# A change to a kernel

A Trainium2 kernel in Tile. Each change is traced through the code before it is run; then its result is given, and at the end why.

## The inputs

From the reference program:

~~~python
D_MODEL = 1024
BATCH = 1
SEQ = 512
DEPTH = 2
CHUNK = 64
EPS = 1e-6
GMLP_BLOCK = 128
A_HEADS = 4
A_WIDTH = D_MODEL // 2
A_HEAD_DIM = A_WIDTH // A_HEADS
POOL_WINDOWS = (2, 4, 8, 16)
B_GROUPS = len(POOL_WINDOWS)
B_WIDTH = D_MODEL // 2
B_GROUP_DIM = B_WIDTH // B_GROUPS
AB_IN_WIDTH = 2 * A_WIDTH + B_WIDTH
AB_OUT_WIDTH = A_WIDTH + B_WIDTH
RWKV_HEAD_DIM = 64
RWKV_HEADS = D_MODEL // RWKV_HEAD_DIM
DECAY_RANK = max(32, round(1.8 * D_MODEL ** 0.5 / 32) * 32)
AAA_RANK = max(32, round(1.8 * D_MODEL ** 0.5 / 32) * 32)
MV_RANK = max(32, round(1.3 * D_MODEL ** 0.5 / 32) * 32)
GATE_RANK = max(32, round(0.6 * D_MODEL ** 0.8 / 32) * 32)
GN_EPS = 64e-5
FFN_HIDDEN = ((8 * D_MODEL // 3 + 255) // 256) * 256
N_EVEN = (DEPTH + 1) // 2
N_ODD = DEPTH // 2
DEPTH_2 = 1
D_MIX = D_MODEL
D_NSA = D_MIX // 2
D_CONV = D_MIX - D_NSA
HEAD_DIM = 64
N_HEADS = D_NSA // HEAD_DIM
N_KV = 2
REP = N_HEADS // N_KV
KV_W = N_KV * HEAD_DIM
N_GATES = 3 * N_HEADS
def setup_inputs(seed=0):
    out = dict(first_inputs(seed))
    for name, value in second_inputs(seed + 1).items():
        if name != "x":
            out[name + "_2"] = value
    return out
def setup_inputs(seed=0):
    import zlib
    import numpy as np
    out = dict(_drawn_inputs(seed))
    spreads = {}
    factors = {'sgu_gain': 3.825,
     'rwkv_w1': 8.0,
     'rwkv_w2': 8.0,
     'rwkv_ln_b': 4.003,
     'pe_cmp_k_2': 4.028,
     'rwkv_a0': 2.742,
     'rwkv_a1': 3.071,
     'rwkv_a2': 3.057,
     'rwkv_k_k': 3.025,
     'rwkv_ln_w': 2.761}
    for name, (base, spread) in spreads.items():
        noise = np.random.default_rng([zlib.crc32(name.encode()), seed]).standard_normal(out[name].shape)
        drawn = base * np.exp(spread * noise) if base else spread * noise
        out[name] = jnp.asarray(drawn.astype(out[name].dtype))
    for name, factor in factors.items():
        out[name] = (out[name] * factor).astype(out[name].dtype)
    return out
~~~

## The kernel

This version passes the check below. Parts that the changes do not touch are left out, as marked.

~~~python
import numpy as np
from contextlib import ExitStack
import concourse.bass as bass
import concourse.tile as tile
from concourse import mybir
from concourse._compat import with_exitstack
F32 = mybir.dt.float32
F32R = mybir.dt.float32r
AF = mybir.ActivationFunctionType
OP = mybir.AluOpType
PSUM = bass.MemoryType.PSUM
T = 512
D = 1024
KT = 8
# ... lines 15 to 29 left out
C_MASK, C_BLK, C_SEL, C_RST, NCST = 128, 256, 384, 512, 1024
def _pack(inp):
# ... lines 32 to 50 left out
    a["ro"] = _blocks(g["rwkv_w_o"][0])
    a["rw1"] = _ktiles(g["rwkv_w1"][0])
# ... lines 53 to 64 stand in the diff
    a["nq"] = blk[0:4]
    a["nkc"], a["nvc"], a["nks"], a["nkw"] = blk[4], blk[5], blk[6], blk[8]
    vg = np.concatenate([w[:, 896:1024], w[:, 1152:1304]], 1)
# ... lines 68 to 87 left out
    vecs = [("mix0", g["mix_norm"][0]), ("mix1", g["mix_norm"][1]), ("ffn0", g["ffn_norm"][0]),
# ... lines 89 to 105 left out
    pc = np.ones((128, 64), np.float32)
    for gi in range(4):
        win = 2 ** (gi + 1)
        pc[:, 16 * gi:16 * gi + win] = win / np.minimum(np.arange(win) + 1, win)
# ... lines 110 to 116 stand in the diff
    s = np.arange(1024)[None, :]
    a["selT"] = np.ascontiguousarray(np.arange(16)[:, None] == s // 64).astype(np.float32)
    return a
class Kernel:
    def __init__(self, ctx, tc, aps, dbg=None):
# ... lines 122 to 124 left out
        self.const = P("const")
        self.ring = P("ring")
        self.main = P("main")
        self.tmp = P("tmp")
        self.ps = P("ps", space=PSUM)
        self.drampool = P("drampool", space=bass.MemoryType.DRAM)
        self.plan = []
        self.n_load = self.n_split = self.n_get = 0
        self.loaded, self.splits = {}, {}
    NRAW, NSPL = 4, 2
# ... lines 135 to 158 stand in the diff
        self._ahead()
        r = self.splits.pop(self.n_get)
        self.n_get += 1
        return r
    def mm3(self, ps, w, x, start, stop, swap=False):
        mm = self.nc.tensor.matmul
        (wh, wl), (xh, xl) = w, x
        mm(ps, wh, xh, start=start, stop=False)
        mm(ps, wh, xl, start=False, stop=False)
        mm(ps, wl, xh, start=False, stop=stop)
    def psum(self, name="mm", bufs=4):
        return self.ps.tile([128, 512], F32, name=name, tag=name, bufs=bufs)
    def t512(self, name, bufs=2, pool=None):
        return (pool or self.tmp).tile([128, 512], F32, name=name, tag=name, bufs=bufs)
    def vec(self, name, i, n=1):
        v, o = VOFF[name]
        return self.vecs[v][:, o + i:o + i + n]
    def xtile(self, slot):
        return self.main.tile([128, 2, 512], F32R, name=f"X{slot}", tag=f"X{slot}")
    def xparts(self, x):
        return x[:, 0, :], x[:, 1, :]
    def split_scaled(self, src, g, slot):
        nc = self.nc
        x = self.xtile(slot)
        nc.scalar.activation(x[:, 0, :], src, AF.Copy, scale=g)
        nc.vector.scalar_tensor_tensor(x[:, 1, :], src, g, x[:, 0, :].bitcast(F32), OP.mult, OP.subtract)
        return x
    def split(self, src, slot):
        nc = self.nc
        x = self.xtile(slot)
# ... lines 189 to 219 stand in the diff
        c = src.shape[1]
        v = self.tmp.tile([128, 8], F32, name="v_" + name, tag="nv")
        r = self.tmp.tile([128, 8], F32, name="r_" + name, tag="nr", bufs=2)
        s = self.tmp.tile([128, 8], F32, name="s_" + name, tag="ns")
# ... lines 224 to 227 left out
        return r
    def stat_cols(self, i=0):
# ... lines 230 to 275 stand in the diff
        nc, a = self.nc, self.a
# ... lines 277 to 293 stand in the diff
            for k in range(KT):
                X.append(self.split_scaled(self.H[:, k, :], self.vec("mix0", k), k))
                self.stat_add(self.H[:, k, :])
            U = pool.tile([128, 4, 512], F32, name="U")
# ... lines 298 to 310 stand in the diff
                for i in range(2):
                    k = 2 * p + i
                    c = slice(i * 512, (i + 1) * 512)
# ... lines 314 to 323 stand in the diff
                nc.vector.scalar_tensor_tensor(V[:, j, :], V[:, j, :], vr[:, j:j + 1], sg, OP.mult, OP.mult)
            def ev_p(gi, ps):
                z = self.t512("z", 2, pool)
                nc.vector.tensor_tensor(z, ps, st["rb"], OP.mult)
# ... lines 328 to 333 left out
                nc.vector.tensor_tensor(cur[:, 0:s], cur[:, 0:s], pcnt[:, 16 * gi:16 * gi + s], OP.mult)
                pd = self.t512("pd", 2, pool)
                nc.vector.scalar_tensor_tensor(pd, cur, 1.0 / s, z, OP.mult, OP.subtract)
                po = self.psum("aux", 4)
# ... lines 338 to 362 stand in the diff
            self.add(a[f"fg{l}"][b])
            self.add(a[f"fu{l}"][b])
# ... lines 365 to 367 left out
    def ffn(self, l):
        nc = self.nc
        X = [self.split_scaled(self.H[:, k, :], self.vec(f"ffn{l}", k), k) for k in range(KT)]
        with self.tc.tile_pool(name=f"ffn{l}", bufs=1) as pool:
            Z = [pool.tile([128, 2, 512], F32R, name=f"Z{i}") for i in range(FT)]
            st = {}
            def ev(b, ps):
# ... lines 375 to 378 left out
                    nc.vector.tensor_tensor(t, ps, st["rb"], OP.mult)
# ... lines 380 to 389 left out
            def ev_d(b, ps):
                h = self.H[:, b, :]
                t = self.t512("t0", 3)
                nc.vector.tensor_tensor(t, ps, st["rb"], OP.mult)
                nc.vector.tensor_tensor(h, h, t, OP.add)
                self.stat_add(h)
                if l:
                    self.stat_add(h, self.vec("final", b), 1)
            self.linear(Z, FT, ev_d, 8)
            if l:
# ... lines 400 to 411 stand in the diff
        self.add(a["rg2"][0])
        self.add(a["rg2"][1])
        for b in range(8):
            self.add(a["ro"][b])
    def pump(self, n):
# ... lines 417 to 422 stand in the diff
        KAP = float(np.exp(-0.5))
        es = ExitStack()
# ... lines 425 to 436 stand in the diff
            nc.vector.scalar_tensor_tensor(hn[:, k, 1:513], self.H[:, k, :], self.vec("mix1", k), rb, OP.mult, OP.mult)
        Hs = dram.tile([128, KT, T], F32, name="Hs")
        nc.gpsimd.dma_start(Hs, self.H)
        def mix(i):
            X = []
            for k in range(KT):
                x = self.t512("t0", 3)
                m = self.vec("mu", 8 * i + k)
                nc.scalar.activation(x, hn[:, k, 1:513], AF.Copy, scale=omu[:, 8 * i + k:8 * i + k + 1])
                nc.vector.scalar_tensor_tensor(x, hn[:, k, 0:512], m, x, OP.mult, OP.add)
                xt = self.xtile(k)
                nc.scalar.copy(xt[:, 0, :], x)
                nc.gpsimd.tensor_tensor(xt[:, 1, :], x, xt[:, 0, :].bitcast(F32), OP.subtract)
                X.append(xt)
            return X
        AR = pool.tile([128, 8, 2, 8, 64], F32, name="AR")
        BK = pool.tile([128, 8, 8, 2, 64], F32, name="BK")
# ... lines 454 to 492 stand in the diff
        nc.scalar.copy(inv[:, 0, :], cr)
        nc.vector.tensor_tensor(inv[:, 1, :], cr, inv[:, 0, :].bitcast(F32), OP.subtract)
        MT = self.main.tile([128, 64, 64], F32, name="MT", tag="H")
# ... lines 496 to 515 stand in the diff
        def mab(b):
            ps = self.psum("aux", 4)
# ... lines 518 to 525 left out
            for e in range(2):
                q = 64 * e
                nc.scalar.copy(MT[q:q + 32, 8 * b:8 * b + 8, :], pv[q:q + 32])
                q += 32
                nc.scalar.copy(MT[q:q + 32, 8 * b:8 * b + 8, 0:32], pv[q:q + 32, :, 0:32])
# ... lines 531 to 545 stand in the diff
        Dm = pool.tile([128, 2, 32, 32], F32, name="Dm", tag="pt", bufs=2)
        Tm = pool.tile([128, 2, 32, 32], F32, name="Tm", tag="pt", bufs=2)
        from collections import deque
        self.bg = deque()
        do = self.bg.append
        for j in range(2):
            do(lambda j=j: nc.vector.transpose(Dm[:, j], MT[:, 32 * j:32 * j + 32, 0:32].rearrange("p l t -> p t l")))
        nc.gpsimd.memset(Tm, 0.0)
# ... lines 554 to 560 stand in the diff
            nc.vector.tensor_tensor(Tm[:, :, s + 1:, 0:s + 1], Tm[:, :, s + 1:, 0:s + 1], o, OP.add)
# ... lines 562 to 602 left out
        st = {}
# ... lines 604 to 616 left out
        def pre_t(c):
            st["BK", c] = X4(4 + c % 2, [128, 8, 128], "BKt")
            st["UV", c] = X4(6 + c % 2, [128, 16, 64], "UV")
            for g in range(2):
# ... lines 621 to 634 stand in the diff
            return st["M", c][h % 2][:, h // 2, :]
        heads = [(h, h // 2, h % 2, slice(64 * (h % 2), 64 * (h % 2) + 64)) for h in range(16)]
        def z2step(c):
            st["Z2"] = ps = self.psum("aux", 4)
# ... lines 639 to 672 left out
        def ystep(c):
# ... lines 674 to 676 left out
            for h, b, e, r in heads:
                mm(pv[r, b, :], st["UV", c][:, h, :], M(c, h)[:, 64:128], start=True, stop=c == 0)
# ... lines 679 to 745 stand in the diff
        def ev_o(b, ps):
            h = self.H[:, b, :]
# ... lines 748 to 751 left out
        self.const2 = self.ctx.enter_context(tc.tile_pool(name="const2", bufs=1))
        self.vecs["vec2"] = self.const2.tile(list(a["vec2"].shape), F32, name="vecs2")
# ... lines 754 to 760 left out
    def bridge(self):
        nc = self.nc
        small = lambda n: self.const2.tile([128, 8], F32, name=n)
        gg = small("gg")
        nc.vector.tensor_tensor(gg, self.vec("final", 0, 8), self.vec("npre", 0, 8), OP.mult)
        self.X = [self.split_scaled(self.H[:, k, :], gg[:, k:k + 1], k) for k in range(KT)]
# ... lines 767 to 775 left out
        self.rc = rc = small("rc")
        nc.vector.tensor_tensor(rc[:, 0:4], r1[:, 0:4], r2[:, 0:4], OP.mult)
        self.rb = self.spread(rc)
# ... lines 779 to 813 left out
    def nsa(self):
        nc, a, tc = self.nc, self.a, self.tc
        mm = nc.tensor.matmul
        X, rb, rc = self.X, self.rb, self.rc
# ... lines 818 to 826 left out
        for i in range(8):
            nc.gpsimd.dma_start(TB[16 * i:16 * i + 16],
                                bass.AP(tensor=self.wdram.tensor, offset=self.wdram.offset + 127 - 16 * i,
                                        ap=[[8191, 16], [1024, 8], [1, 512]]))
        XC = {}
        for w in range(2):
# ... lines 833 to 839 stand in the diff
                xf = pool.tile([128, 16, 2, 32], F32, name="xf", tag="P", bufs=2)
# ... lines 841 to 859 left out
        KS = pool.tile([128, 2, 2, 2, 512], F32R, name="KS")
        for br in range(2):
            def ev_k(ps, br=br):
                t = self.t512("t0", 3)
                nc.vector.tensor_tensor(t, ps, rb, OP.mult)
                for gi in range(2):
                    r, o = slice(64 * gi, 64 * gi + 64), slice(64 - 64 * gi, 128 - 64 * gi)
                    hi, lo = KS[:, br, gi, 0, :], KS[:, br, gi, 1, :]
# ... lines 868 to 872 left out
        VP = pool.tile([128, 2, 4, 2, 320], F32R, name="VP")
# ... lines 874 to 877 left out
        for n in (3, 3, 2):
            hi, lo = self.get()
            for i in range(n):
                c = slice(280 * i, 280 * i + 280)
                for j in range(4):
                    tk = slice(j * 128, (j + 1) * 128)
                    self.mm3(pv[j][:, 0:280], (X[k][:, 0, tk], X[k][:, 1, tk]), (hi[:, c], lo[:, c]), k == 0, k == 7)
                k += 1
        for j in range(4):
# ... lines 887 to 890 left out
            hi, lo = (VP[:, i, j, :, 64:320].rearrange("p b (g d) -> p b g d", g=2)[:, :, :, 0:64] for i in range(2))
            nc.scalar.copy(hi, t4)
            nc.vector.tensor_tensor(lo, t4, hi.bitcast(F32), OP.subtract)
        HT = []
        for w in range(2):
            ps = self.psum("aux", 4)
            for p in range(4):
                hi, lo = self.get()
                for i in range(4):
                    ki = 4 * p + i
                    c, x = slice(256 * i, 256 * i + 256), slice(64 * ki, 64 * ki + 64)
                    self.mm3(ps[:64, 0:256], (XC[w][:, 0, x], XC[w][:, 1, x]), (hi[:, c], lo[:, c]), ki == 0, ki == 15)
            h = self.t512("t0", 3)
            nc.scalar.activation(h[:64, 0:256], ps[:64, 0:256], AF.Gelu_apprx_tanh)
# ... lines 905 to 911 stand in the diff
        ps = self.psum("aux", 4)
        for i in range(2):
            mm(ps[:, 0:64], k2[:, i, :], HT[0][:, i, :], start=i == 0, stop=i == 1)
# ... lines 915 to 918 left out
        ps = self.psum("aux", 4)
        for gi in range(2):
# ... lines 921 to 924 left out
        for gi in range(2):
            for r in range(4):
                pp, e = divmod(r, 2)
                q, d = slice(32 * r, 32 * r + 32), slice(64 * e, 64 * e + 64)
                src = ps[q, 64 * gi:64 * gi + 64]
# ... lines 930 to 936 stand in the diff
        def ev_cv(b, ps):
            i, j = divmod(b, 3)
            t = self.t512("t0", 3)
            nc.vector.tensor_tensor(t, ps, rb, OP.mult)
            p = cx[i % 2]
            if j == 0:
                st["c"] = t
# ... lines 944 to 950 stand in the diff
        CB = pool.tile([128, 8, 4, 32], F32, name="CB", tag="P", bufs=2)
# ... lines 952 to 958 left out
        for hf in range(2):
            ps = self.psum("aux", 4)
            pv = ps.rearrange("p (q h n) -> p q h n", q=2, h=8)
            for i in range(2):
                qt = 2 * hf + i
                for h in range(8):
                    gi = h // 4
# ... lines 966 to 972 left out
        nc.scalar.activation(zc, zc, AF.Exp, scale=-1.0)
# ... lines 974 to 980 left out
        for gi in range(2):
# ... lines 982 to 989 left out
        O = pool.tile([128, 4, 512], F32, name="O", tag="XC1")
        off = [0, 128, 384, 768]
        def s_part(u):
            h, br = divmod(u, 2)
            gi = h // 4
# ... lines 995 to 1027 left out
        def v_part(u, Ts):
            h, br = divmod(u, 2)
            pr, e = divmod(h, 2)
            gi = h // 4
# ... lines 1032 to 1048 left out
        Y = [self.split(O[:, i, :], i) for i in range(4)] + [self.split(CO[:, i, :], 4 + i) for i in range(4)]
# ... lines 1050 to 1052 left out
        def ev_o(b, ps):
            nc.scalar.copy(yb[:, b, :], ps)
            self.stat_add(ps)
        self.linear(Y, KT, ev_o, 8)
        rbp = self.stat_end()[1]
        self.stat_start()
# ... lines 1059 to 1065 stand in the diff
        nc = self.nc
        nc.scalar.activation(y, p[:, 2:514], AF.Copy, scale=self.vec(w, 2 * n + i))
        nc.vector.scalar_tensor_tensor(y, p[:, 1:513], self.vec(w, n + i), y, OP.mult, OP.add)
# ... lines 1069 to 1077 left out
    def ffn2(self):
        nc = self.nc
        X = [self.split_scaled(self.H[:, k, :], self.vec("fpre", k), k) for k in range(KT)]
        with self.tc.tile_pool(name="ffn2", bufs=1) as pool:
# ... lines 1082 to 1085 left out
            st = {}
            def ev(b, ps):
# ... lines 1088 to 1090 left out
                nc.vector.tensor_tensor(p[:, 2:514], ps, st["rb"], OP.mult)
# ... lines 1092 to 1104 left out
            def ev_d(b, ps):
# ... lines 1106 to 1108 left out
                ys.append(y)
            self.linear(Z, FT, ev_d, 8)
            rb = self.stat_end()[1]
# ... lines 1112 to 1118 stand in the diff
        self.plan_ffn(0)
        self.plan_rwkv()
        self.plan_ffn(1)
# ... lines 1122 to 1129 stand in the diff
        self.ffn(0)
        self.out("h0", self.H)
# ... lines 1132 to 1162 left out
~~~

## The check

Each version is built for the chip and then run in the instruction-level simulator with its race detector on. The run must end, and the outputs must be finite and agree with the reference within bounds. A version can fail by a data race, a semaphore race, a deadlock, NaN or inf, wrong values, a read of memory that it has not written, or a refusal by the build. The simulator fills memory that was never written with NaN and refuses most reads of bytes that still belong to an earlier tile. Tile gives a tile its slot at its first write; tiles of one tag take their slots in the order in which the code first writes them, while other ready work may be reordered; a deadlock over slots is found when the kernel is built.

## Change 1, to the kernel above

~~~diff
--- before.py
+++ after.py
@@ -53,12 +53,12 @@
     a["ra1"] = _ktiles(g["rwkv_a1"][0])
     a["rg1a"] = _ktiles(g["rwkv_g1"][0][:, :128])
     a["rg1b"] = _ktiles(g["rwkv_g1"][0][:, 128:])
-    a["rw2"] = np.ascontiguousarray(g["rwkv_w2"][0])
-    a["ra2"] = np.ascontiguousarray(g["rwkv_a2"][0])
+    a["rw2"] = np.tile(g["rwkv_w2"][0], (2, 1))
+    a["ra2"] = np.tile(g["rwkv_a2"][0], (2, 1))
     g2 = np.zeros((2, 128, 2, 512), np.float32)
     for i in range(2):
         g2[i, :, 0] = g["rwkv_g2"][0][:128, 512 * i:512 * i + 512]
-        g2[i, :32, 1] = g["rwkv_g2"][0][128:, 512 * i:512 * i + 512]
+        g2[i, 64:96, 1] = g["rwkv_g2"][0][128:, 512 * i:512 * i + 512]
     a["rg2"] = g2.reshape(2, 128, 1024)
     w = g["w_in_2"][0]
     blk = _blocks(w[:, :1280])
@@ -110,7 +110,7 @@
     a["pcnt"] = pc
     p, f = np.arange(128)[:, None], np.arange(128)[None, :]
     c[:, C_MASK:C_MASK + 128] = np.where(f < 64, p % 64 < f, p % 64 <= f - 64)
-    c[:, C_BLK:C_BLK + 128] = (p // 64 == f // 64) / 64.0
+    c[:, C_BLK:C_BLK + 128] = (p == f) - (p // 64 == f // 64) / 64.0
     c[:, C_SEL:C_SEL + 128] = f % 16 == 2 * (f // 16) + p // 64
     c[:, C_RST:C_RST + 512] = np.arange(512)[None, :] % 64 > 0
     a["cst"] = c
@@ -135,24 +135,29 @@
     def out(self, name, ap):
         if name in self.dbg:
             self.nc.gpsimd.dma_start(self.dbg[name], ap)
-    def add(self, ap):
-        self.plan.append(ap)
+    def add(self, ap, prep=None):
+        self.plan.append((ap, prep))
+    def _load(self):
+        ap = self.plan[self.n_load][0]
+        p, f = ap.shape
+        raw = self.ring.tile([128, 1024], F32, name="raw", tag="raw", bufs=self.NRAW)
+        self.nc.sync.dma_start(raw[:p, :f], ap)
+        self.loaded[self.n_load] = raw[:p, :f]
+        self.n_load += 1
     def _ahead(self):
         nc = self.nc
         while self.n_split < min(self.n_get + self.NSPL, len(self.plan)):
             while self.n_load < min(self.n_split + self.NRAW, len(self.plan)):
-                ap = self.plan[self.n_load]
-                p, f = ap.shape
-                raw = self.ring.tile([128, 1024], F32, name="raw", tag="raw", bufs=self.NRAW)
-                nc.sync.dma_start(raw[:p, :f], ap)
-                self.loaded[self.n_load] = raw
-                self.n_load += 1
-            p, f = self.plan[self.n_split].shape
+                self._load()
+            prep = self.plan[self.n_split][1]
             raw = self.loaded.pop(self.n_split)
+            if prep:
+                raw = prep(raw)
+            p, f = raw.shape
             hi = self.ring.tile([128, 1024], F32R, name="whi", tag="whi", bufs=self.NSPL)
             lo = self.ring.tile([128, 1024], F32R, name="wlo", tag="wlo", bufs=self.NSPL)
-            nc.scalar.copy(hi[:p, :f], raw[:p, :f])
-            nc.vector.tensor_tensor(lo[:p, :f], raw[:p, :f], hi[:p, :f].bitcast(F32), OP.subtract)
+            nc.scalar.copy(hi[:p, :f], raw)
+            nc.vector.tensor_tensor(lo[:p, :f], raw, hi[:p, :f].bitcast(F32), OP.subtract)
             self.splits[self.n_split] = (hi, lo)
             self.n_split += 1
     def get(self):
@@ -189,31 +194,37 @@
         nc.scalar.copy(x[:, 0, :], src)
         nc.vector.tensor_tensor(x[:, 1, :], src, x[:, 0, :].bitcast(F32), OP.subtract)
         return x
-    def linear(self, xs, kts, evac, nblk, width=128):
+    def linear(self, xs, kts, evac, nblk, width=128, order=None):
         for b in range(nblk):
             ps = self.psum()
             done = 0
             while done < kts:
                 hi, lo = self.get()
-                for i in range(min(8, kts - done)):
+                for n in range(min(8, kts - done)):
+                    i = order[n] if order else n
                     k = done + i
                     c = slice(i * width, (i + 1) * width)
-                    self.mm3(ps[:width, :], (hi[:, c], lo[:, c]), self.xparts(xs[k]), k == 0, k == kts - 1)
+                    self.mm3(ps[:width, :], (hi[:, c], lo[:, c]), self.xparts(xs[k]), done + n == 0,
+                             done + n == kts - 1)
                 done += min(8, kts - done)
             evac(b, ps)
     def stat_start(self, n=1):
         self.acc = [self.tmp.tile([128, 512], F32, name="acc", tag="acc", bufs=1) if i == 0 else
                     self.t512("acc2", 1, self.phase) for i in range(n)]
         self.acc_n = [0] * n
+        self.last = [None] * n
     def stat_add(self, src, g=1.0, i=0):
         nc = self.nc
         acc = self.acc[i]
         if self.acc_n[i] == 0:
             nc.scalar.activation(acc, src, AF.Square, scale=g)
         else:
-            sq = self.t512("sq")
+            sq = self.t512("sq", 3)
             nc.scalar.activation(sq, src, AF.Square, scale=g)
-            nc.gpsimd.tensor_tensor(acc, acc, sq, OP.add)
+            if self.acc_n[i] < KT - 1:
+                nc.gpsimd.tensor_tensor(acc, acc, sq, OP.add)
+            else:
+                self.last[i] = sq
         self.acc_n[i] += 1
     def rsqrt_cols(self, src, n, eps, name):
         nc = self.nc
@@ -230,46 +241,53 @@
         nc = self.nc
         ps = self.psum("aux", 4)
         for j in range(4):
-            nc.tensor.matmul(ps[:, j:j + 1], self.acc[i][:, j * 128:(j + 1) * 128], self.ones[:, 0:1],
-                             start=True, stop=True)
+            for x in (self.acc[i], self.last[i]):
+                nc.tensor.matmul(ps[:, j:j + 1], x[:, j * 128:(j + 1) * 128], self.ones[:, 0:1],
+                                 start=x is self.acc[i], stop=x is not self.acc[i])
         return ps[:, 0:4]
-    def spread(self, rc, bufs=1):
+    def spread(self, rc, bufs=1, shift=False):
         nc = self.nc
-        dg = self.t512("sq").rearrange("p (a b) -> p a b", a=4)
+        dg = self.t512("sq", 3).rearrange("p (a b) -> p a b", a=4)
         nc.vector.tensor_tensor(dg, self.ident[:, None, :].to_broadcast([128, 4, 128]),
                                 rc[:, 0:4, None].to_broadcast([128, 4, 128]), OP.mult)
         ps = self.psum("aux", 4)
         nc.tensor.matmul(ps, self.ones, dg.rearrange("p a b -> p (a b)"), start=True, stop=True)
-        rb = self.tmp.tile([128, 512], F32, name="rb", tag="rb", bufs=bufs)
-        nc.scalar.copy(rb, ps)
-        return rb
-    def stat_end(self):
+        rb = self.tmp.tile([128, 514], F32, name="rb", tag="rb", bufs=bufs)
+        if shift:
+            nc.gpsimd.memset(rb[:, 0:1], 0.0)
+        nc.scalar.copy(rb[:, 1:513], ps)
+        return rb if shift else rb[:, 1:513]
+    def stat_end(self, shift=False):
         rc = self.rsqrt_cols(self.stat_cols(), D, EPS, "n")
-        return rc, self.spread(rc)
+        return rc, self.spread(rc, shift=shift)
     def consts(self):
         nc, a = self.nc, self.a
         self.H = self.main.tile([128, KT, T], F32, name="H")
+        self.vecs = {"vec": self.const.tile(list(a["vec"].shape), F32, name="vecs")}
+        nc.gpsimd.dma_start(self.vecs["vec"], a["vec"])
         for k in range(KT):
             nc.sync.dma_start(self.H[:, k, :], a["xT"][k])
-        self.vecs = {"vec": self.const.tile(list(a["vec"].shape), F32, name="vecs")}
-        nc.scalar.dma_start(self.vecs["vec"], a["vec"])
+            if k < 1:
+                self._load()
         cst = self.const.tile(list(a["cst"].shape), F32, name="cst")
-        nc.scalar.dma_start(cst, a["cst"])
+        nc.gpsimd.dma_start(cst, a["cst"])
         self.ident = cst[:, 0:128]
         self.mask = cst[:, C_MASK:C_MASK + 128]
-        self.blk = cst[:, C_BLK:C_BLK + 128]
+        self.cen = cst[:, C_BLK:C_BLK + 128]
         self.sel = cst[:, C_SEL:C_SEL + 128].rearrange("p (b h) -> p b h", b=8)
         self.rst = cst[:, C_RST:C_RST + 512]
         self.ones = self.const.tile([128, 128], F32, name="ones")
         nc.vector.memset(self.ones, 1.0)
+        self.omu = self.const.tile([128, 48], F32, name="omu")
+        nc.vector.tensor_scalar(self.omu, self.vec("mu", 0, 48), -1.0, 1.0, OP.mult, OP.add)
     def plan_mixer0(self):
         a = self.a
-        for b in range(4):
-            self.add(a["win_u"][b])
         for p in range(4):
             self.add(a["win_v"][:, p * 1024:(p + 1) * 1024])
         for b in range(4):
             self.add(a["win_p"][b])
+        for b in range(4):
+            self.add(a["win_u"][b])
         for b in range(8):
             self.add(a["wout"][b])
     def mixer0(self):
@@ -277,17 +295,17 @@
         with ExitStack() as es:
             pool = es.enter_context(self.tc.tile_pool(name="m0", bufs=1))
             sw = pool.tile([128, 4, 128], F32, name="sw")
-            nc.scalar.dma_start(sw, a["sguw"])
+            nc.gpsimd.dma_start(sw, a["sguw"])
             pw = pool.tile([128, 4, 128], F32, name="pw")
-            nc.scalar.dma_start(pw, a["poolw"])
+            nc.gpsimd.dma_start(pw, a["poolw"])
             sb = pool.tile([128, 4, 128], F32, name="sb")
-            nc.scalar.dma_start(sb, bass.AP(tensor=a["sgub"].tensor, offset=a["sgub"].offset,
+            nc.gpsimd.dma_start(sb, bass.AP(tensor=a["sgub"].tensor, offset=a["sgub"].offset,
                                             ap=[[0, 128], [128, 4], [1, 128]]))
             sg = pool.tile([128, 512], F32, name="sg")
-            nc.scalar.dma_start(sg, bass.AP(tensor=a["sgug"].tensor, offset=a["sgug"].offset,
+            nc.gpsimd.dma_start(sg, bass.AP(tensor=a["sgug"].tensor, offset=a["sgug"].offset,
                                             ap=[[0, 128], [1, 512]]))
             pcnt = pool.tile([128, 64], F32, name="pcnt")
-            nc.scalar.dma_start(pcnt, a["pcnt"])
+            nc.gpsimd.dma_start(pcnt, a["pcnt"])
             nc.gpsimd.memset(sw[64:128, :, 0:64], 0.0)
             X = []
             self.stat_start()
@@ -298,13 +316,6 @@
             V = pool.tile([128, 4, 512], F32, name="V")
             YB = pool.tile([128, 4, 512], F32, name="YB")
             st = {}
-            def ev_u(b, ps):
-                if b == 0:
-                    st["rc"], st["rb"] = self.stat_end()
-                t = self.t512("t0", 3)
-                nc.vector.tensor_tensor(t, ps, st["rb"], OP.mult)
-                nc.scalar.activation(U[:, b, :], t, AF.Gelu)
-            self.linear(X, KT, ev_u, 4)
             pv = [self.psum() for _ in range(4)]
             for p in range(4):
                 hi, lo = self.get()
@@ -314,10 +325,11 @@
                     for j in range(4):
                         tk = slice(j * 128, (j + 1) * 128)
                         self.mm3(pv[j], (X[k][:, 0, tk], X[k][:, 1, tk]), (hi[:, c], lo[:, c]), k == 0, k == KT - 1)
+            st["rc"], st["rb"] = self.stat_end()
             vs = pool.tile([128, 4], F32, name="vs")
             for j in range(4):
                 nc.scalar.activation(V[:, j, :], pv[j], AF.Gelu, scale=st["rc"][:, j:j + 1])
-                sq = self.t512("sq")
+                sq = self.t512("sq", 3)
                 nc.scalar.activation(sq, V[:, j, :], AF.Square, accum_out=vs[:, j:j + 1])
             vr = self.rsqrt_cols(vs, 512, EPS, "v")
             for j in range(4):
@@ -338,25 +350,28 @@
                 nc.tensor.matmul(po, pw[:, gi, :], pd, start=True, stop=True)
                 nc.scalar.activation(YB[:, gi, :], po, AF.Copy, scale=self.vec("pools", gi))
             self.linear(X, KT, ev_p, 4)
-            Y = []
-            for h in range(4):
-                ps = self.psum("aux", 4)
+            def ev_u(h, ps):
+                t = self.t512("t0", 3)
+                nc.vector.tensor_tensor(t, ps, st["rb"], OP.mult)
+                nc.scalar.activation(U[:, h, :], t, AF.Gelu)
+                pm = self.psum("aux", 4)
                 for n in range(4):
-                    nc.tensor.matmul(ps[:, n * 128:(n + 1) * 128], V[:, n, h * 128:(h + 1) * 128], sw[:, h, :],
+                    nc.tensor.matmul(pm[:, n * 128:(n + 1) * 128], V[:, n, h * 128:(h + 1) * 128], sw[:, h, :],
                                      start=True, stop=True)
                 t = self.t512("t0", 3)
-                nc.vector.tensor_tensor(t.rearrange("p (a b) -> p a b", a=4), ps.rearrange("p (a b) -> p a b", a=4),
+                nc.vector.tensor_tensor(t.rearrange("p (a b) -> p a b", a=4), pm.rearrange("p (a b) -> p a b", a=4),
                                         sb[:, h:h + 1, :].to_broadcast([128, 4, 128]), OP.add)
-                nc.vector.tensor_tensor(t, t, U[:, h, :], OP.mult)
-                Y.append(self.split(t, h))
-            for gi in range(4):
-                Y.append(self.split(YB[:, gi, :], 4 + gi))
+                nc.vector.tensor_tensor(U[:, h, :], t, U[:, h, :], OP.mult)
+            self.linear(X, KT, ev_u, 4)
+            Y = {}
+            for k in (4, 5, 6, 7, 0, 1, 2, 3):
+                Y[k] = self.split(YB[:, k - 4, :] if k > 3 else U[:, k, :], k)
             self.stat_start()
             def ev_o(b, ps):
                 h = self.H[:, b, :]
                 nc.vector.tensor_tensor(h, h, ps, OP.add)
                 self.stat_add(h)
-            self.linear(Y, KT, ev_o, 8)
+            self.linear(Y, KT, ev_o, 8, order=(4, 5, 6, 7, 0, 1, 2, 3))
     def plan_ffn(self, l):
         a = self.a
         for b in range(FT):
@@ -400,12 +415,13 @@
                 self.bridge()
     def plan_rwkv(self):
         a = self.a
-        self.add(a["rw1"])
+        self.add(a["rw1"], lambda r: self.prep_mu(r, 1, 64, (0, 1)))
+        self.add(a["ra1"], lambda r: self.prep_mu(r, 4, 64, (0, 1)))
         self.add(a["rw2"])
-        self.add(a["ra1"])
         self.add(a["ra2"])
-        self.add(a["rg1a"])
-        self.add(a["rg1b"])
+        self.add(a["rg1a"], lambda r: self.prep_mu(r, 5, 128, (0,)))
+        self.add(a["rg1a"], lambda r: self.prep_mu(r, 5, 128, (1,)))
+        self.add(a["rg1b"], lambda r: self.prep_mu(r, 5, 32, (0, 1)))
         for n in ("rk", "rr", "rv"):
             for b in range(8):
                 self.add(a[n][b])
@@ -417,6 +433,14 @@
         for _ in range(n):
             if self.bg:
                 self.bg.popleft()()
+    def prep_mu(self, raw, i, n, which):
+        t = self.ring.tile([128, 1024], F32, name="wmu", tag="raw", bufs=self.NRAW)
+        t = t[:, :8 * n * len(which)].rearrange("p (k s n) -> p k s n", k=8, n=n)
+        for j, w in enumerate(which):
+            m = (self.omu if w == 0 else self.vec("mu", 0, 48))[:, 8 * i:8 * i + 8]
+            self.nc.vector.tensor_tensor(t[:, :, j, :], raw.rearrange("p (k n) -> p k n", k=8),
+                                         m[:, :, None].to_broadcast([128, 8, n]), OP.mult)
+        return t.rearrange("p k s n -> p (k s n)")
     def rwkv(self):
         nc, a, tc = self.nc, self.a, self.tc
         mm = nc.tensor.matmul
@@ -425,12 +449,19 @@
         pool = es.enter_context(tc.tile_pool(name="rw", bufs=1))
         dram = es.enter_context(tc.tile_pool(name="rwd", bufs=1, space=bass.MemoryType.DRAM))
         selT = pool.tile([128, 2048], F32, name="selT", tag="pt", bufs=2)
-        nc.scalar.dma_start(selT[:16, 0:1024], a["selT"])
-        selTr = pool.tile([16, 8, 128], F32R, name="selTr")
-        nc.scalar.copy(selTr.rearrange("p b f -> p (b f)"), selT[:16, 0:1024])
-        omu = pool.tile([128, 48], F32, name="omu")
-        nc.vector.tensor_scalar(omu, self.vec("mu", 0, 48), -1.0, 1.0, OP.mult, OP.add)
-        rb = self.stat_end()[1]
+        selTr = pool.tile([48, 8, 128], F32R, name="selTr")
+        for q in (0, 32):
+            nc.scalar.dma_start(selT[q:q + 16, 0:1024], a["selT"])
+            nc.scalar.copy(selTr[q:q + 16].rearrange("p b f -> p (b f)"), selT[q:q + 16, 0:1024])
+        small = pool.tile([128, 2, 512], F32R, name="small")
+        omu = self.omu
+        nka = pool.tile([128, 8], F32, name="nka")
+        nc.vector.tensor_scalar(nka, self.vec("k_a", 0, 8), -1.0, None, OP.mult)
+        selr = pool.tile([128, 8, 16], F32R, name="selr")
+        nc.scalar.copy(selr, self.sel)
+        X = [self.split_scaled(self.H[:, k, :], self.vec("mix1", k), k) for k in range(KT)]
+        rbs = self.stat_end(shift=True)[1]
+        rb = rbs[:, 1:513]
         hn = pool.tile([128, KT, 514], F32, name="hn", tag="hn")
         nc.gpsimd.memset(hn[:, :, 0:1], 0.0)
         for k in range(KT):
@@ -454,39 +485,66 @@
         PC = pool.tile([128, 8, 8], F32, name="PC")
         A, R, B, K = AR[:, :, 0], AR[:, :, 1], BK[:, :, :, 0, :], BK[:, :, :, 1, :]
         c64 = lambda t: t.rearrange("p (c t) -> p c t", c=8)
-        low = pool.tile([64, 2, 512], F32R, name="low", tag="low")
-        def lowrank(i, func, dst, bias):
-            X = mix(i)
-            lo_t = self.t512("t0", 3)
+        def lowrank(func):
+            res = []
             def ev(b, ps):
-                nc.scalar.activation(lo_t[:64, :], ps[:64, :], func)
-                nc.scalar.copy(low[:, 0, :], lo_t[:64, :])
-                nc.vector.tensor_tensor(low[:, 1, :], lo_t[:64, :], low[:, 0, :].bitcast(F32), OP.subtract)
-            self.linear(X, KT, ev, 1, 64)
+                u, w = self.t512("t0", 3), self.t512("t0", 3)
+                nc.vector.tensor_tensor(u[:64], ps[:64], rb[:64], OP.mult)
+                nc.gpsimd.memset(w[:64, 0:1], 0.0)
+                nc.vector.tensor_tensor(w[:64, 1:512], ps[64:128, 0:511], rb[64:128, 0:511], OP.mult)
+                nc.vector.tensor_tensor(u[:64], u[:64], w[:64], OP.add)
+                if func is not None:
+                    nc.scalar.activation(u[:64], u[:64], func)
+                low = pool.tile([128, 2048], F32R, name="low", tag="pt", bufs=2)[:, 0:512]
+                nc.scalar.copy(low[:64], u[:64])
+                nc.vector.tensor_tensor(low[64:128], u[:64], low[:64].bitcast(F32), OP.subtract)
+                res.append(low)
+            self.linear(X, KT, ev, 1)
+            return res[0]
+        def second(low, dst, bias):
             wh, wl = self.get()
             for b in range(8):
                 ps = self.psum()
                 c = slice(b * 128, (b + 1) * 128)
-                self.mm3(ps, (wh[:64, c], wl[:64, c]), self.xparts(low), True, True)
+                mm(ps, wh[:, c], low, start=True, stop=False)
+                mm(ps, wl[:, c], low, start=False, stop=True)
                 nc.scalar.activation(dst[:, b], c64(ps), AF.Sigmoid, bias=self.vec(bias, b))
-        lowrank(1, AF.Tanh, A, "w0")
-        lowrank(4, AF.Copy, B, "a0")
-        X = mix(5)
-        GA = pool.tile([128, 512], F32, name="GA")
-        GB = pool.tile([32, 512], F32, name="GB")
-        self.linear(X, KT, lambda b, ps: nc.scalar.activation(GA, ps, AF.Sigmoid), 1)
-        self.linear(X, KT, lambda b, ps: nc.scalar.activation(GB, ps[:32, :], AF.Sigmoid), 1, 32)
+        lw, la = lowrank(AF.Tanh), lowrank(None)
+        second(lw, A, "w0")
+        second(la, B, "a0")
+        GA = self.tmp.tile([128, 512], F32, name="GA", tag="acc", bufs=1)
+        GB = self.t512("t0", 3)[64:96]
+        gp = []
+        self.linear(X, KT, lambda b, ps: gp.append(ps), 2)
+        self.linear(X, KT, lambda b, ps: gp.append(ps), 1, 64)
+        for dst, p, q, n in ((GA, gp[0], gp[1], 128), (GB, gp[2][:32], gp[2][32:64], 32)):
+            w = self.t512("t0", 3)
+            w = w if n == 128 else w[64:96]
+            rq = rb if n == 128 else rb[32:64]
+            nc.vector.tensor_tensor(dst, p, rb[:n], OP.mult)
+            nc.gpsimd.memset(w[:, 0:1], 0.0)
+            nc.vector.tensor_tensor(w[:, 1:512], q[:, 0:511], rq[:, 0:511], OP.mult)
+            nc.vector.tensor_tensor(dst, dst, w, OP.add)
+            nc.scalar.activation(dst, dst, AF.Sigmoid)
+        nc.scalar.copy(small[64:96, 0, :], GB)
+        nc.vector.tensor_tensor(small[64:96, 1, :], GB, small[64:96, 0, :].bitcast(F32), OP.subtract)
         X = mix(2)
         pn = self.psum("aux", 4)
+        def head_sums(ps, q, b):
+            x = pool.tile([128, 2, 512], F32R, name="hs", tag="pt", bufs=2)
+            nc.scalar.copy(x[:, 0, :], q)
+            nc.gpsimd.tensor_tensor(x[:, 1, :], q, x[:, 0, :].bitcast(F32), OP.subtract)
+            for i in range(2):
+                mm(ps[:16, :], selr[:, b, :], x[:, i, :], start=b == 0 and i == 0, stop=b == 7 and i == 1)
         def ev_k(b, ps):
             nc.scalar.copy(K[:, b], c64(ps))
-            sq = self.t512("sq")
+            sq = self.t512("sq", 3)
             nc.scalar.activation(sq, ps, AF.Square, scale=self.vec("k_k", b))
-            mm(pn[:16, :], self.sel[:, b, :], sq, start=b == 0, stop=b == 7)
+            head_sums(pn, sq, b)
         self.linear(X, KT, ev_k, 8)
         X = mix(0)
-        inv = pool.tile([64, 2, 512], F32R, name="inv", tag="low")[:16]
-        cx, cs, cr = (self.t512(n, m)[:16, :] for n, m in (("sq", 2), ("t0", 3), ("t0", 3)))
+        inv = small[0:16]
+        cx, cs, cr = (self.t512(n, m)[:16, :] for n, m in (("sq", 3), ("t0", 3), ("t0", 3)))
         nc.vector.tensor_scalar(cx, pn[:16, :], 1e-24, None, OP.max)
         nc.scalar.activation(cs, cx, AF.Sqrt)
         self.newton(cr, cx, cs)
@@ -496,20 +554,21 @@
         def prep(b):
             pt = pool.tile([128, 4, 512], F32, name="pt", tag="pt", bufs=2)
             kk, cum, pinv, t = pt[:, 0, :], pt[:, 1, :], pt[:, 2, :], pt[:, 3, :]
+            t2 = cum
             ps = self.psum("aux", 4)
-            mm(ps, selTr[:, b, :], inv[:, 0, :], start=True, stop=False)
-            mm(ps, selTr[:, b, :], inv[:, 1, :], start=False, stop=True)
+            mm(ps, selTr[0:16, b, :], inv[:, 0, :], start=True, stop=False)
+            mm(ps, selTr[0:16, b, :], inv[:, 1, :], start=False, stop=True)
             nc.vector.scalar_tensor_tensor(c64(kk), K[:, b], self.vec("k_k", b), c64(ps), OP.mult, OP.mult)
             nc.vector.tensor_tensor_scan(cum, self.rst, AR[:, b, 0].rearrange("p c t -> p (c t)"), 0.0,
                                          OP.mult, OP.add)
             nc.scalar.activation(R[:, b], c64(cum), AF.Exp, scale=-KAP)
             nc.scalar.activation(pinv, cum, AF.Exp, scale=KAP)
             nc.gpsimd.tensor_copy(PC[:, b, :], R[:, b, :, 63])
-            nc.vector.tensor_scalar(t, B[:, b], 1.0, self.vec("k_a", b), OP.subtract, OP.mult)
-            nc.vector.scalar_tensor_tensor(t, t, 1.0, K[:, b], OP.add, OP.mult)
-            nc.vector.tensor_tensor(K[:, b], c64(t), c64(pinv), OP.mult)
-            nc.vector.tensor_tensor(c64(t), B[:, b], c64(kk), OP.mult)
-            nc.vector.tensor_tensor(B[:, b], c64(t), c64(pinv), OP.mult)
+            nc.scalar.activation(c64(t), B[:, b], AF.Identity, scale=self.vec("k_a", b), bias=nka[:, b:b + 1])
+            nc.vector.scalar_tensor_tensor(c64(t), c64(t), 1.0, K[:, b], OP.add, OP.mult)
+            nc.gpsimd.tensor_tensor(c64(t2), B[:, b], c64(kk), OP.mult)
+            nc.vector.tensor_tensor(B[:, b], c64(t2), c64(pinv), OP.mult)
+            nc.gpsimd.tensor_tensor(K[:, b], c64(t), c64(pinv), OP.mult)
             nc.vector.scalar_tensor_tensor(A[:, b, :, 1:64], c64(kk)[:, :, 1:64], -1.0, R[:, b, :, 0:63],
                                            OP.mult, OP.mult)
             nc.gpsimd.tensor_scalar(A[:, b, :, 0:1], c64(kk)[:, :, 0:1], -1.0, None, OP.mult)
@@ -531,15 +590,15 @@
         pb = self.psum("aux", 4)
         def ev_r(b, ps):
             nc.vector.tensor_tensor(R[:, b], c64(ps), R[:, b], OP.mult)
-            q = self.t512("sq")
+            q = self.t512("sq", 3)
             nc.vector.scalar_tensor_tensor(c64(q), R[:, b], self.vec("r_k", b), K[:, b], OP.mult, OP.mult)
-            mm(pb[:16, :], self.sel[:, b, :], q, start=b == 0, stop=b == 7)
+            head_sums(pb, q, b)
             mab(b)
             if b < 7:
                 prep(b + 1)
         prep(0)
         self.linear(X, KT, ev_r, 8)
-        bon = pool.tile([64, 2, 512], F32R, name="bon", tag="low")[:16]
+        bon = small[0:16]
         nc.scalar.copy(bon[:, 0, :], pb[:16, :])
         nc.vector.tensor_tensor(bon[:, 1, :], pb[:16, :], bon[:, 0, :].bitcast(F32), OP.subtract)
         X = mix(3)
@@ -554,7 +613,7 @@
         nc.gpsimd.memset(Tm.rearrange("p j t s -> p j (t s)")[:, :, 0::33], 1.0)
         def sub(s):
             n = 31 - s
-            o = self.t512("sq")[:, :2 * n * (s + 1)].rearrange("p (j t r) -> p j t r", j=2, t=n)
+            o = self.t512("sq", 3)[:, :2 * n * (s + 1)].rearrange("p (j t r) -> p j t r", j=2, t=n)
             sh = [128, 2, n, s + 1]
             nc.vector.tensor_tensor(o, Dm[:, :, s + 1:, s:s + 1].to_broadcast(sh),
                                     Tm[:, :, s:s + 1, 0:s + 1].to_broadcast(sh), OP.mult)
@@ -621,14 +680,14 @@
                 ps = self.psum()
                 for i in range(4):
                     b = 4 * g + i
-                    mm(ps[:, i * 128:(i + 1) * 128], BK[:, b, c].rearrange("p s t -> p (s t)"), self.ident,
-                       start=True, stop=True)
+                    nc.tensor.transpose(ps[:, i * 128:(i + 1) * 128], BK[:, b, c].rearrange("p s t -> p (s t)"),
+                                        self.ident)
                 nc.scalar.copy(st["BK", c][:, 4 * g:4 * g + 4, :], ps.rearrange("p (a b) -> p a b", a=4))
             for g in range(2):
                 ps = self.psum()
                 for i in range(4):
                     b = 4 * g + i
-                    mm(ps[64:128, i * 128:(i + 1) * 128], v[:, b, c * 64:c * 64 + 64], self.ident,
+                    mm(ps[64:128, i * 128:(i + 1) * 128], v[:, b, c * 64:c * 64 + 64], self.cen,
                        start=True, stop=True)
                 nc.scalar.copy(st["UV", c][64:128, 8 * g:8 * g + 8, :], ps[64:128].rearrange("p (a b) -> p a b", a=8))
         def M(c, h):
@@ -679,67 +738,64 @@
                 if c:
                     mm(pv[r, b, :], S[r, b, :], AR[r, b, 1, c, :], start=False, stop=True)
             nc.scalar.copy(R[:, :, c, :], pv)
-        def gn1(c):
-            ps = self.psum("aux", 4)
-            mm(ps, self.blk, R[:, :, c, :], start=True, stop=True)
-            st["yc"] = yc = self.t512("t0", 3)
-            nc.vector.tensor_tensor(yc.rearrange("p (b t) -> p b t", b=8), R[:, :, c, :],
-                                    ps.rearrange("p (b t) -> p b t", b=8), OP.subtract)
-            st["sq"] = sq = self.t512("sq")
-            nc.scalar.activation(sq, yc, AF.Square)
-        def gn2(c):
-            ps = self.psum("aux", 4)
-            mm(ps, self.blk, st["sq"], start=True, stop=True)
-            x, s, r = self.t512("sq"), self.t512("t0", 3), self.t512("t0", 3)
-            nc.vector.tensor_scalar(x, ps, 64e-5, None, OP.add)
+            st["sq"] = sq = self.t512("sq", 3)
+            nc.scalar.activation(sq, ps, AF.Square)
+        pvar = self.psum("aux", 4)
+        rst = small[32:48]
+        def gn(c):
+            tk = slice(64 * c, 64 * c + 64)
+            for b in range(8):
+                mm(pvar[32:48, tk], self.sel[:, b, :], st["sq"][:, 64 * b:64 * b + 64], start=b == 0, stop=b == 7)
+            q = self.t512("t0", 3)[32:48].rearrange("p (a t) -> p a t", a=8)
+            x, s, r = q[:, 0], q[:, 1], q[:, 2]
+            nc.vector.tensor_scalar(x, pvar[32:48, tk], 1.0 / 64, 64e-5, OP.mult, OP.add)
             nc.scalar.activation(s, x, AF.Sqrt)
             self.newton(r, x, s)
-            nc.vector.tensor_tensor(R[:, :, c, :], st["yc"].rearrange("p (b t) -> p b t", b=8),
-                                    r.rearrange("p (b t) -> p b t", b=8), OP.mult)
+            nc.scalar.copy(rst[:, 0, tk], r)
+            nc.vector.tensor_tensor(rst[:, 1, tk], r, rst[:, 0, tk].bitcast(F32), OP.subtract)
         pre_m(0)
         pre_t(0)
         z2step(0)
         for c in range(8):
             zstep(c)
-            if c:
-                gn1(c - 1)
             if c < 7:
                 pre_m(c + 1)
             ustep(c)
             if c:
-                gn2(c - 1)
+                gn(c - 1)
             if c < 7:
                 pre_t(c + 1)
                 z2step(c + 1)
             sstep(c) if c < 7 else None
             ystep(c)
-        gn1(7)
-        gn2(7)
+        gn(7)
         self.out("wy", AR)
         self.H = self.main.tile([128, KT, T], F32, name="H", tag="H")
         nc.gpsimd.dma_start(self.H, Hs)
-        G = pool.tile([128, 4, 512], F32R, name="G", tag="pt", bufs=2)
+        G = pool.tile([128, 2, 512], F32R, name="G", tag="pt", bufs=2)
         nc.scalar.copy(G[:, 0, :], GA)
         nc.vector.tensor_tensor(G[:, 1, :], GA, G[:, 0, :].bitcast(F32), OP.subtract)
-        nc.scalar.copy(G[:32, 2, :], GB)
-        nc.vector.tensor_tensor(G[:32, 3, :], GB, G[:32, 2, :].bitcast(F32), OP.subtract)
         X = []
         for b in range(8):
             if b % 4 == 0:
                 wh, wl = self.get()
             pbn = self.psum("aux", 4)
             for i in range(2):
-                mm(pbn, selTr[:, b, :], bon[:, i, :], start=i == 0, stop=i == 1)
+                mm(pbn, selTr[0:16, b, :], bon[:, i, :], start=i == 0, stop=i == 1)
             pg = self.psum("aux", 4)
             c = slice(b % 4 * 128, b % 4 * 128 + 128)
             d = slice(512 + b % 4 * 128, 640 + b % 4 * 128)
             self.mm3(pg, (wh[:, c], wl[:, c]), (G[:, 0, :], G[:, 1, :]), True, False)
-            self.mm3(pg, (wh[:32, d], wl[:32, d]), (G[:32, 2, :], G[:32, 3, :]), False, True)
+            self.mm3(pg, (wh[64:96, d], wl[64:96, d]), (small[64:96, 0, :], small[64:96, 1, :]), False, True)
+            bv = v[:, b, :]
+            nc.vector.tensor_tensor(bv, bv, pbn, OP.mult)
+            nc.scalar.activation(bv, bv, AF.Identity, bias=self.vec("ln_b", b))
+            pr = self.psum("aux", 4)
+            for i in range(2):
+                mm(pr, selTr[32:48, b, :], rst[:, i, :], start=i == 0, stop=i == 1)
             y = self.t512("t0", 3)
-            nc.scalar.activation(c64(y), R[:, b], AF.Identity, scale=self.vec("ln_w", b), bias=self.vec("ln_b", b))
-            bv = self.t512("sq")
-            nc.vector.tensor_tensor(bv, v[:, b, :], pbn, OP.mult)
-            nc.vector.tensor_tensor(y, y, bv, OP.add)
+            nc.vector.scalar_tensor_tensor(c64(y), R[:, b], self.vec("ln_w", b), c64(pr), OP.mult, OP.mult)
+            nc.gpsimd.tensor_tensor(y, y, bv, OP.add)
             nc.vector.tensor_tensor(y, y, pg, OP.mult)
             X.append(self.split(y, b))
         self.stat_start()
@@ -833,7 +889,7 @@
             def ev_c(ps, w=w):
                 t = self.t512("t0", 3)
                 nc.vector.tensor_tensor(t, ps, rb, OP.mult)
-                A2 = self.t512("sq").rearrange("p (g u) -> p g u", g=2)
+                A2 = self.t512("sq", 3).rearrange("p (g u) -> p g u", g=2)
                 for gi in range(2):
                     for par in range(2):
                         nc.scalar.copy(A2[64 * par:64 * par + 64, gi, :], t[64 * gi:64 * gi + 64, par::2])
@@ -905,7 +961,7 @@
             pt = self.psum("aux", 4)
             for i in range(2):
                 nc.tensor.transpose(pt[:, 64 * i:64 * i + 64], h[:64, 128 * i:128 * i + 128], self.ident[:64, :64])
-            ht = pool.tile([128, 2, 64], F32, name=f"HT{w}")
+            ht = pool.tile([128, 516], F32, name="ht", tag=f"cx{w}")[:, 0:128].rearrange("p (k n) -> p k n", k=2)
             nc.scalar.copy(ht, pt[:, 0:128].rearrange("p (k n) -> p k n", k=2))
             HT.append(ht)
         KC = pool.tile([128, 2, 64], F32R, name="KC")
@@ -930,7 +986,7 @@
                 nc.scalar.copy(VCP[q, 0, gi, pp, d], src)
                 nc.vector.tensor_tensor(VCP[q, 1, gi, pp, d], src, VCP[q, 0, gi, pp, d].bitcast(F32), OP.subtract)
         CO = pool.tile([128, 4, 512], F32, name="CO", tag="XC0")
-        cx = [pool.tile([128, 516], F32, name=f"cx{i}") for i in range(2)]
+        cx = [pool.tile([128, 516], F32, name="cx", tag=f"cx{i}") for i in range(2)]
         for i in range(2):
             nc.vector.memset(cx[i][:, 0:2], 0.0)
         st = {}
@@ -944,7 +1000,7 @@
             elif j == 1:
                 nc.vector.tensor_tensor(p[:, 2:514], st["c"], t, OP.mult)
             else:
-                y = self.t512("sq")
+                y = self.t512("sq", 3)
                 self.conv(y, p, "cmw", 4, i)
                 nc.vector.tensor_tensor(CO[:, i, :], y, t, OP.mult)
         self.linear(X, KT, ev_cv, 12)
@@ -1059,7 +1115,7 @@
         for k in range(KT):
             t = self.t512("t0", 3)
             nc.vector.scalar_tensor_tensor(t, yb[:, k, :], self.vec("npost", k), rbp, OP.mult, OP.mult)
-            nc.vector.tensor_tensor(self.H[:, k, :], self.H[:, k, :], t, OP.add)
+            nc.gpsimd.tensor_tensor(self.H[:, k, :], self.H[:, k, :], t, OP.add)
             self.stat_add(self.H[:, k, :])
         es.close()
     def conv(self, y, p, w, n, i):
@@ -1112,7 +1168,7 @@
             for k in range(KT):
                 t = self.t512("t0", 3)
                 nc.vector.scalar_tensor_tensor(t, ys[k], self.vec("fpost", k), rb, OP.mult, OP.mult)
-                nc.vector.tensor_tensor(t, t, self.H[:, k, :], OP.add)
+                (nc.gpsimd if k % 2 else nc.vector).tensor_tensor(t, t, self.H[:, k, :], OP.add)
                 nc.sync.dma_start(self.a["out"][k], t)
     def build(self, upto=99):
         self.plan_mixer0()
@@ -1122,8 +1178,8 @@
         self.plan_nsa()
         self.plan_ffn2()
         self.consts()
+        self.mixer0()
         self.bias_scratch()
-        self.mixer0()
         self.out("h0m", self.H)
         if upto == 0:
             return
~~~

### Trace

1. The diff, in order:
- `_pack`: `rw2`, `ra2` become [128,1024] (stacked twice). The last 32 rows of `rg2` move to 64:96. `C_BLK` becomes identity minus the block mean.
- `add`, `_load`, `_ahead`: plan entries carry `prep`, and `prep(raw)` runs before the hi/lo copies. Tags `raw` (4), `whi`, `wlo` (2).
- `linear`: new `order`, with flags on `done + n`.
- Stats: the last square is kept in `last`, `sq` gets 3 buffers, `rb` is 514 wide.
- `consts`: DMAs move to gpsimd, `omu` moves to const, one early `_load`.
- `mixer0`: order is V, P, U, and Y is split in order 4..7, 0..3.
- `plan_rwkv`, `prep_mu`: mu is folded into weights, in a new tile `wmu` of tag `raw`.
- `rwkv`: lowrank, gates, `small`, `head_sums`, `prep`, centred V, `gn`, final loop.
- `nsa`, `ffn2`, `build`: `ht` shares tag `cx{w}`, some adds go to gpsimd, `bias_scratch` runs later.

2. Packed ranks. DECAY_RANK = round(1.8)*32 = 64, AAA_RANK = 64, GATE_RANK = round(4.8)*32 = 160 = 128 + 32. `np.tile(...,(2,1))` gives 128 rows. With `low[:64]` = hi and `low[64:128]` = lo, `mm(ps, wh[:, c], low)` plus `mm(ps, wl[:, c], low)` contracts 128 rows and gives all four cross products. Closed.

3. Shapes in `prep_mu`. `rw1` is [128,512]; n=64 and two parts give 8*2*64 = 1024 columns. Block k has columns 0:64 for 1-mu and 64:128 for mu, as `ps[:64]` and `ps[64:128]` expect. `rg1a` taken once per part gives 8*128 = 1024. `rg1b` gives 8*2*32 = 512 with width 64. Each fits `raw`'s 1024 columns. The plan order rw1, ra1, rw2, ra2, rg1a, rg1a, rg1b matches two `lowrank`, two `second`, `linear(...,2)`, `linear(...,1,64)`. Closed.

4. Slots of the ring. The constant `NRAW, NSPL = 4, 2` is not changed. Call N the plan index of `rw1`. First an ordinary trip: for n_split = 0, `while self.n_load < min(self.n_split + self.NRAW, len(self.plan))` loads to n_load = 4, so raw 0..3 hold the four slots. The early `_load` in `consts` only moves raw 0 forward. The copies of raw 0 need no new `raw` tile, so slot 0 is released and raw 4 may take it at n_split = 1. That is balanced at exactly four.

5. The trip n_split = N. The inner loop first issues raw N+3, with raw N, N+1, N+2 (rw1, ra1, rw2) already loaded; raw N+3 is ra2. It takes the slot that raw N-1 gives back. All four slots are now held by N..N+3. Then `prep(raw)` runs `t = self.ring.tile([128, 1024], F32, name="wmu", tag="raw", bufs=self.NRAW)` and its first write is `self.nc.vector.tensor_tensor(t[:, :, j, :], raw.rearrange(...), ...)`. This is a fifth tile of a four-slot tag.

6. Can any of the four be released before that write?
- raw N: read by the very instruction that first writes `wmu`, and by the j=1 one after it. It stays live until `wmu` has a slot.
- raw N+1 (ra1): its reader is its own `prep_mu`, which first writes another `raw` tile. That one comes after `wmu` N in the tag's order.
- raw N+2 (rw2) and raw N+3 (ra2): their readers are `nc.scalar.copy(hi[:p, :f], raw)` and the subtract. Those write `whi` N+2 and N+3, and `whi` tiles are first written in code order, after `whi` N. `whi` N is copied from `wmu` N.
None can go first.

7. Could `wmu` take its slot before raw N+3? The DMA into raw N+3 stands before the prep call in `_ahead`, and tiles of one tag are first written in code order, so no. The limit len(plan) does not shorten the lookahead: after N come seven low-rank entries, then 24 blocks of `rk`, `rr`, `rv` and more. The wait is circular: `wmu` N waits for a release of raw N..N+3, and each of those waits for `wmu` N. No schedule escapes this.

8. Does the build refuse something while the code is traced? New partition offsets: `ps[64:128, 0:511]` with `rb[64:128, 0:511]` into `w[:64, 1:512]` has its inputs on one range. `gp[2][32:64]` goes with `rb[32:64]` into 64:96. `small[64:96]` with `wh[64:96]`, and `selTr[32:48]` with `small[32:48]`, agree in contraction rows. All starts are 0, 32 or 64. The new gpsimd operands (`sq`, `q`, `cum`, `kk`, `y`, `bv`, `self.H`) are in SBUF, so the ban on GpSimd touching PSUM in the Trainium skill's page "PSUM — Partial Sum Buffer" is kept. No new vector instruction has two PSUM tensors: `c64(pr)` meets `R` from SBUF. No refusal seen.

9. Space in the `rwkv` pool: `low` (4096 B) becomes `small` (4096 B); `GA` and `GB` leave (4096 B); `selr` adds 512 B, `nka` 32 B; `tmp` adds 2048 B for `sq` and 32 B, with padding, for `rb`; const gains what `omu` loses. The net is smaller.

10. Stats. `stat_add` is called eight times per accumulator. Calls 2 to 7 meet `self.acc_n[i] < KT - 1` and add; the eighth stores `last`. `stat_cols` runs start on `acc` and stop on `last` for each column before the next column starts, so clearing the bank's bits at the next start loses nothing. The third `sq` buffer leaves room for `spread`. Closed.

11. `linear` with `order`: trips n = 0..7 use k = 4,5,6,7,0,1,2,3 with weight columns from the same i, start at n=0 and stop at n=7. For FT inputs the order is None. `ev_u` reads V after scaling and `st["rb"]`, which is set before `ev_p`. Closed.

12. Group norm. V is transposed against `cen` (symmetric), so every update is on centred value columns, and y, linear in them, is centred. The variance is then `1/64` of the head sum of squares, per `pvar[32:48, tk]`; each chunk's group of eight matmuls ends before the next starts. The bonus uses uncentred `v`. `small[0:16]`, `[32:48]` and `[64:96]` are disjoint. The `aux` demand beside the long-lived `pvar` depends partly on left-out lines of `zstep` and `ustep`; not decided here.

13. Tag `pt` (2 slots): `selT`, then two `low` tiles. `selT` is last read by the `selTr` copies before them, and both lows are read by `second` before the first `hs`. `GA` on `acc` comes after `stat_end` has read the old `acc`. Of tag `t0`, `GB` holds one slot beside one `w` at a time. These close. `ht` on `cx{w}` is read for `KC` and the value part before the `cx` memsets.

14. Weighing. The numerical changes hold wherever printed. The fault is in steps 5 to 7: five live tiles on a four-slot tag at the first prepared weight, with the fifth's writer being the reader of the first. It is certain on every schedule and would be met when the build assigns slots, before any simulation. The undecided `aux` question would at most add another fault of the same kind. The forecast is a deadlock over the slots of tag `raw`.

Verdict before the run: it deadlocks (chance of passing: 5 in 100).

### Result

The version deadlocked.

~~~text
DeadlockException: Deadlock detected!
Tile wmu_3281 (needed by I-3282, InstTensorTensor from kernel.py::441) is waiting for a slot of tag 'raw' of pool 'ring' (bufs=4); all of that tag's slots are held by raw_3188, raw_3219, raw_3249, raw_3279.
If the tiles on a line above must be live at the same time, raise bufs= for their tag or give some of them another tag.
  line 1214, in kernel: with tile.TileContext(nc) as tc:
~~~

## Trying a fix

Steps 5 to 7 found this: wmu_3281, first written by I-3282, wants a slot of `raw` (bufs=4) while raw_3188, raw_3219, raw_3249 and raw_3279 hold all four. Loading one fewer tile ahead leaves the prepared copy its slot without new SBUF.

~~~diff
--- before.py
+++ after.py
@@ -148,5 +148,5 @@
         nc = self.nc
         while self.n_split < min(self.n_get + self.NSPL, len(self.plan)):
-            while self.n_load < min(self.n_split + self.NRAW, len(self.plan)):
+            while self.n_load < min(self.n_split + self.NRAW - 1, len(self.plan)):
                 self._load()
             prep = self.plan[self.n_split][1]
~~~

At split N only raw N, N+1 and N+2 are unsplit, so `wmu` N takes the slot of raw N-1. Raw N+3 then takes raw N's slot, and `wmu` N+1 takes that of `wmu` N; ra1 and the three gate entries repeat this at four slots. No bytes are added. The remaining risk is a hidden second fault: the `aux` count beside `pvar`, a left-out `newton`, or SBUF space with the third `sq`. Passing is more likely than not. Chance of passing: 77 in 100.

The patched version passed the check.

The pass confirms that a lookahead of three leaves `wmu` a slot; the undecided `aux` demand and the left-out `newton` did not stop this version either. The patch cures the fault, though the patched version was not run on a chip. It gives up one raw tile of lookahead for every entry, those without a `prep` too.

## Why change 1 failed

The deciding rule is Tile's, as the check states it: a tile gets its slot at its first write, and tiles of one tag are first written in code order, so a later `whi` or `wmu` cannot go ahead to free a raw. Before the change, splitting an entry asked for no further tile of tag `raw`, so four raws in four slots were enough.

On a chip. The build stops while the instructions are being ordered, so no program exists and nothing reaches a chip.

The trace in hindsight. Steps 5 to 7 decided it, and the message bears them out.

Step 7 is false in one count: "after N come seven low-rank entries". The plan has seven including `rw1` itself, so six follow; the argument does not depend on it.

Step 12 left the `aux` demand open on left-out lines, and step 13 took the readers of `ht` from lines partly left out. The deadlock settles neither. The patched version keeps both pieces of code unchanged and passed, so neither stopped its build or its simulation.

To carry over. When a prefetch loop fills every slot of a tag and a change adds a tile of that tag between the load and its consumer, count the prefetched tiles plus the new one at its first write, and check whether any holder can be released before it.
